# A change to a kernel

A Trainium2 kernel in raw Bass. Each change is traced through the code before it is run; then its result is given, and at the end why.

## The inputs

From the reference program:

~~~python
D_MODEL = 2048
BATCH = 1
SEQ = 256
DEPTH = 2
EXPAND = 2
D_INNER = EXPAND * D_MODEL
PLE_DIM = 256
N_MIXERS = 2
POOL_WINDOWS = (2, 4, 8, 16)
N_POOL_GROUPS = len(POOL_WINDOWS)
POOL_GROUP_DIM = D_INNER // N_POOL_GROUPS
LRU_HEADS = 16
LRU_BLOCK = D_INNER // LRU_HEADS
CONV_WIDTH = 4
LRU_C = 8.0
RMS_EPS = 1e-6
N_POOL_LAYERS = (DEPTH + 1) // 2
N_LRU_LAYERS = DEPTH // 2
MLA_HEADS = 8
MLA_NOPE = 128
MLA_ROPE = 64
MLA_QK = MLA_NOPE + MLA_ROPE
MLA_V = 128
MLA_Q_RANK = 512
MLA_KV_RANK = 512
MLA_WIDTH = MLA_HEADS * MLA_V
ROPE_THETA = 10000.0
Q_BLOCK = 128
SGU_GROUPS = 8
SGU_CHUNK = 128
SGU_WIDTH = 1024
SGU_GROUP_DIM = SGU_WIDTH // SGU_GROUPS
GLA_HEADS = 4
GLA_DK = 128
GLA_DV = 256
GLA_GATE_RANK = 16
GLA_TAU = 16.0
GLA_CHUNK = 128
GLA_WIDTH = GLA_HEADS * GLA_DV
N_BRANCH = 3
BRANCH_WIDTH = 1024
EPS = 1e-6
IN_COLS = sum(IN_SIZES)
IN_SPLITS = tuple(int(c) for c in np.cumsum(IN_SIZES)[:-1])
_drawn_inputs = setup_inputs
def setup_inputs(seed=0):
    out = dict(first_inputs(seed))
    for name, value in second_inputs(seed + 1).items():
        if name != "x":
            out[name + "_2"] = value
    return out
def setup_inputs(seed=0):
    import zlib
    import numpy as np
    out = dict(_drawn_inputs(seed))
    spreads = {}
    factors = {'conv_b': 3.203,
     'lru_ba': 8.0,
     'lru_bx': 8.0,
     'g_ple_in': 3.72,
     'norm_g_2': 8.0,
     'mla_cq_norm_2': 8.0,
     'mla_ckv_norm_2': 8.0,
     'mla_w_uq_2': 3.654,
     'mla_q_norm_2': 8.0,
     'mla_k_norm_2': 8.0,
     'sgu_v_norm_2': 8.0,
     'sgu_b_s_2': 8.0,
     'gla_w_a2_2': 5.455,
     'gla_b_a_2': 8.0,
     'gla_o_norm_2': 8.0}
    for name, (base, spread) in spreads.items():
        noise = np.random.default_rng([zlib.crc32(name.encode()), seed]).standard_normal(out[name].shape)
        drawn = base * np.exp(spread * noise) if base else spread * noise
        out[name] = __import__('jax').numpy.asarray(drawn.astype(out[name].dtype))
    for name, factor in factors.items():
        out[name] = (out[name] * factor).astype(out[name].dtype)
    return out
~~~

## The kernel

This version passes the check below. Parts that the changes do not touch are left out, as marked.

~~~python
from contextlib import ExitStack
import numpy as np
import concourse.bass as bass
from concourse import mybir
P = 128
HALF = P // 2
T = 256
D = 2048
DI = 4096
ND = D // P
NI = DI // P
PLE = 256
NP_ = PLE // P
UNIT_TILES = 8
UNIT = UNIT_TILES * P
SLOTS = 4
LOOKAHEAD = SLOTS - 1
# ... lines 18 to 20 left out
CHUNKS = ((0, 1), (1, 2), (2, 4), (4, 8), (8, 12), (12, 16))
# ... lines 22 to 26 left out
LATE_SUMS = (1, 2, 3, 4)
MIX_ORDER = (2, 1, 0)
LRU_BANKS = 6
# ... lines 30 to 36 stand in the diff
EPS = 1e-6
POOL_WINDOWS = (2, 4, 8, 16)
PAD = 16
TAPS = 4
HEADS = 16
A_HEADS, NOPE, ROPE, RANK = 8, 128, 64, 512
# ... lines 43 to 53 left out
class Product:
    def __init__(self, depth, operand):
        self.depth, self.operand = depth, operand
class Stage:
    def __init__(self, name, products, turns, readers):
        self.name, self.products, self.turns, self.readers = name, products, turns, readers
# ... lines 60 to 65 left out
        self.units = tile // UNIT_TILES
        self.width = len(products)
# ... lines 68 to 71 left out
        self.fed = name in FED
        self.by_rows = self.fed
        self.by_token = name in BY_TOKEN
    def bank(self, i, j):
        if self.fed and i < 2:
            return WIDE_BANKS[j]
# ... lines 78 to 84 stand in the diff
    def last_unit(self, i, j):
        whole = self.by_token or self.by_rows and i == 0
        return self.units - 1 if whole else self.products[j].last_unit
# ... lines 88 to 130 left out
def build(nc, weights, x_in, x_first_in, p_in, channels, inv_counts, tables, positions, w_a2, w_s, b_s, x_scratch,
          out):
    with ExitStack() as ctx:
# ... lines 134 to 138 left out
        w_hi = sb("w_hi", [P, SLOTS, UNIT], F32R)
        w_lo = sb("w_lo", [P, SLOTS, UNIT], F32R)
        sb("xs_offset", [P, 112])
        xs = sb("xs", [P, ND, 2 * T], F32R)
# ... lines 143 to 151 left out
        power = sb("power", [P, 6])
        ones_col, eps_col, eps4_col, eps128_col = (power[:, 2:3], power[:, 3:4], power[:, 1:2],
                                                   power[:, 4:5])
        chan = sb("chan", [P, N_CHANNELS])
        with ExitStack() as temps:
            taps_in = sb("taps_in", [P, 2, PAD + T], F32, temps)
            p_raw = sb("p_raw", [P, NP_, T], F32, temps)
# ... lines 159 to 168 left out
        def place(name, at, shape, dt=F32):
            with ExitStack() as over:
                if at:
                    sb(f"under_{name}", [P, int(at * 256)], F32, over)
                return sb(name, shape, dt, over)[:]
        inner, wide = place("inner", 0, [P, NI, 2 * T], F32R), place("wide", 64, [P, NI, T])
        o_buf, x_buf = wide[:, 0:ND, :], wide[:, ND:NI, :]
        gated = place("gated", 0, [P, ND, T])
        win, inv_count = place("win", 96, [P, 6, PAD + T]), place("inv_count", 103, [P, 4, PAD])
# ... lines 178 to 183 stand in the diff
        g_x, g_e = place("g_x", 16, [P, 4, T]), place("g_e", 20, [P, 4, T])
        g_d = [place("g_d0", 16, [P, 4, T]), place("g_d1", 20, [P, 4, T])]
        b_cum, g_q = place("b_cum", 24, [P, 4, T]), place("g_q", 28, [P, 4, T])
# ... lines 187 to 217 left out
        pm = ctx.enter_context(nc.psum_tensor("pm", [P, 3, 2 * T], F32))
        raw_in = [sem(f"raw_in{s}") for s in range(SLOTS)]
        hi_done, lo_done, pe_mark = sem("hi_done"), sem("lo_done"), sem("pe_mark")
        dve_read, act_read = sem("dve_read"), sem("act_read")
        act_ready, res_ready = sem("act_ready"), sem("res_ready")
# ... lines 223 to 227 left out
        p_loaded, p_hi, p_ready = sem("p_loaded"), sem("p_hi"), sem("p_ready")
        x_updated, x_hi, x_sq, xs_ready = sem("x_updated"), sem("x_hi"), sem("x_sq"), sem("xs_ready")
# ... lines 230 to 253 left out
        row_spread, row_copied = sem("row_spread"), sem("row_copied")
# ... lines 255 to 269 left out
        def stage(name, products, turns, signals, count=None, readers=None):
            s = Stage(name, products, turns, readers or "D" * len(products))
            s.layer = layer
            s.counts = {}
            s.signals, s.count = signals, count or turns * len(products)
            s.n_banks = {"lru": LRU_BANKS, "squared": ALL_BANKS, "plain": ALL_BANKS}.get(name, BANKS)
            s.by_rows = s.fed or name == "wo" or name == "squared" and layer == 1
            stages.append(s)
        for layer in range(2):
# ... lines 279 to 283 left out
            else:
                stage("conv", [Product(ND, from_xs) for _ in range(4)], NI // 4, "t q p")
                lru = []
                for h in range(4):
                    lru += [Product(2, lambda turn, k, h=h: inner[:, turn * 8 + 2 * h + k, :])
                            for _ in range(4)] + [Product(ND, from_xs) for _ in range(2)]
# ... lines 290 to 299 stand in the diff
            stage("gqk", four(), 2, "")
            stage("rope_k", [Product(ND, from_xs)], 1, "")
            stage("gv", by_token(ND, from_xs), 2, "")
# ... lines 303 to 319 left out
        unit0 = bank0 = mark0 = 0
# ... lines 321 to 354 left out
        def used_before(s, i, u):
            if u:
                return used(s, i, u - 1)
            return used(s, i - 1, s.units - 1) if i else s.mark0
        def product_end(s, i, j):
            p = s.products[j]
            if s.by_token:
                return i * len(s.marks) + (s.mark0 + len(s.marks))
            if s.fed and i < 2:
                return s.mark0 + 2 * len(s.marks)
            if s.by_rows and i == 0:
                return s.mark0 + len(s.marks)
            return i * len(s.marks) + (s.mark0 + s.marks_to(p.first_tile + p.depth))
# ... lines 368 to 370 left out
        READ = {"D": dve_read, "A": act_read}
        def read_of(s, i, j):
            e = s.readers[j]
            return READ[e], i * s.readers.count(e) + (s.read0[e] + s.readers[:j + 1].count(e))
# ... lines 375 to 381 stand in the diff
        def occupant(s, i, j):
            n, b = stages.index(s), s.bank(i, j)
            while True:
                j -= 1
                if j < 0:
                    i, j = i - 1, s.width - 1
                if i < 0:
                    n -= 1
                    if n < 0:
                        return None
                    s = stages[n]
                    i, j = s.turns - 1, s.width - 1
                if s.bank(i, j) == b:
                    return s, i, j
# ... lines 396 to 428 left out
        def _(sp):
# ... lines 430 to 443 left out
            for s in stages:
                def turn(i):
# ... lines 446 to 456 left out
        def _(pe):
            def products(s, i, ready, after, side):
                tile = 0
                for j, p in enumerate(s.products):
                    bank = product_bank(s, i, j)
                    held = occupant(s, i, j)
# ... lines 463 to 465 left out
                    while k < p.depth:
                        u, c = divmod(p.first_tile + k, UNIT_TILES)
                        n = min(p.depth - k, UNIT_TILES - c)
                        slot = (s.unit0 + u) % SLOTS
# ... lines 470 to 634 left out
            def keep_warm(count):
                for _ in range(count):
                    nc.tensor.matmul(pm[:, 0, 0:P], mean_d[:, :], mean_d[:, :], start=True, stop=True)
# ... lines 638 to 788 left out
            def attention_output(c, h):
# ... lines 790 to 794 left out
                nc.tensor.matmul(pm[:, 2, P:T], v1, probs_t[:, T:T + P], start=False, stop=True,
                                 skip_group_check=True).then_inc(att_o, 1)
            def attention(c):
# ... lines 798 to 812 left out
                for h in range(A_HEADS + 2):
                    yield 79 + 3 * h
                    if h < A_HEADS:
                        attention_scores(c, h)
                    if h >= 2:
# ... lines 818 to 823 stand in the diff
            pe.wait_ge(consts_ready, 1)
# ... lines 825 to 830 stand in the diff
                        pe.wait_ge(att_done, A_HEADS)
                    fed_turn(s, feeds, "ple" if s.name == "gate" else "enter")
# ... lines 833 to 844 left out
                elif s.name == "plain":
                    def ready(j, k):
                        if j == 0:
                            pe.wait_ge(p_ready, l * NP_ + k + 1)
# ... lines 849 to 857 left out
                if s.name in ("uq", "uk"):
                    pe.wait_ge(res_ready, ends[l, "latent"]["q"])
                for i in range(2 if s.fed else 1 if s.by_rows else 0, s.turns):
# ... lines 861 to 863 left out
                    if s.name == "pooled":
                        pe.wait_ge(tile_split, i * 8 + 8)
                    elif s.name == "lru":
# ... lines 867 to 892 stand in the diff
        @block.scalar
        def _(sc):
            def split_hi(n, slot, free):
                if n >= n_units:
                    return
                sc.wait_ge(raw_in[slot], (n - slot) * 4 + 16)
                wait(sc, pe_mark, free)
                nc.scalar.activation(w_hi[:, slot, :], raw[:, slot, :], ACT.Copy).then_inc(hi_done, 1)
            def hi_tiles(f, gain, chunk):
                k0, k1 = CHUNKS[chunk]
                if f == 0:
                    sc.wait_ge(x_first[chunk], 16)
# ... lines 905 to 911 stand in the diff
            def fetch_x(b):
                k0, k1 = CHUNKS[b]
                sc.dma_start(x_buf[:, k0:k1, :], x_in[:, k0:k1, :]).then_inc(x_first[b], 16)
            def squares(f, b):
                if f == 5 and b >= 2:
# ... lines 917 to 922 stand in the diff
            def fed_turn(s, f, gain):
                def split(u):
                    n_ = s.unit0 + u + LOOKAHEAD
                    split_hi(n_, n_ % SLOTS, used_before(s, u // s.units, u % s.units))
                if f == 0:
# ... lines 928 to 930 left out
                    for first_, (ready_, made) in enumerate(((raw_half, half_hi), (raw_in[0], hi_done))):
                        w = slice(first_ * UNIT // 2, (first_ + 1) * UNIT // 2)
                        sc.wait_ge(ready_, 16)
                        nc.scalar.activation(w_hi[:, 0, w], raw[:, 0, w], ACT.Copy).then_inc(made, 1)
# ... lines 935 to 960 left out
                    sc.wait_ge(chan_in, 16)
                elif f < 5:
# ... lines 963 to 968 stand in the diff
                    if s.name == "gate":
                        split(2)
                        hi_tiles(f, gain, 3)
# ... lines 972 to 996 left out
            def root(l, which, width=D, eps=eps_col):
                q = norms[l, which]
                sc.wait_ge(ms_ready, q + 1)
                wait(sc, rstd_ready, q)
                nc.scalar.activation(rms[:], ms_bank[:, 0:T], ACT.Sqrt, scale=D / width,
                                     bias=eps).then_inc(root_ready, 1)
            def gate_root(l):
                q = norms[l, "gate"]
# ... lines 1005 to 1012 stand in the diff
                    .then_inc(scaled, 1)
            def rope_tables():
# ... lines 1015 to 1066 left out
            def attention(c):
# ... lines 1068 to 1097 left out
                for h in range(A_HEADS + 2):
                    g = c * A_HEADS + h
                    if h >= 2:
                        yield 80 + 3 * h
                        sc.wait_ge(att_o, g - 1)
                        nc.scalar.activation(q_buf[:, h - 2, :], pm[:, 2, 0:T], ACT.Copy).then_inc(att_done, 1)
                    yield 81 + 3 * h if h else 80
                    if 1 <= h <= A_HEADS:
                        sc.wait_ge(att_turned, g)
                        nc.scalar.activation(probs_t[:], pm[:, 1, 0:3 * P], ACT.Copy).then_inc(att_pt, 1)
# ... lines 1108 to 1120 left out
            sc.wait_ge(mean_made, 1)
            nc.scalar.activation(power[:, 5:6], mean_d[:, 0:1], ACT.Copy)
            feeds = gelus = 0
# ... lines 1124 to 1129 stand in the diff
                        for m in (ND - 2, ND - 1):
                            scale_gated(feeds // 2 - 1, m)
                    fed_turn(s, feeds, f"g_pre{l}" if l < 2 and s.name != "gate" else f"g_ple_in{l}" if l < 2 else
# ... lines 1133 to 1143 left out
                if s.name == "gqk":
                    sc.wait_ge(pe_mark, s.mark0)
# ... lines 1146 to 1166 left out
                def head_root(i, h):
# ... lines 1168 to 1170 left out
                    nc.scalar.activation(m_, m_, ACT.Sqrt, scale=1.0 / 16).then_inc(lru_root, 1)
                def turn(i):
                    for u in range(s.units):
                        n_ = s.unit0 + u + LOOKAHEAD
# ... lines 1175 to 1177 left out
                        if s.name == "lru":
# ... lines 1179 to 1183 left out
                                    for j in range(2):
                                        tanh_z(*((i, h - 1) if h else (i - 1, 3)), j)
                            elif q == 2:
# ... lines 1187 to 1201 stand in the diff
                            if s.name == "squared":
                                sc.wait_ge(pe_mark, product_end(s, i_, j))
                                wait(sc, pool_done, m + (s.base["p"] - 3))
                                nc.scalar.activation(o_buf[:, m, :], product_bank(s, i_, j), ACT.Copy,
                                                     scale=col(f"g_post{l}", m))
                                nc.scalar.activation(val[:, j, :], product_bank(s, i_, j), ACT.Square)\
                                    .then_inc(act_read, 1)
# ... lines 1209 to 1211 left out
                            if s.name == "latent":
                                sc.wait_ge(*read_of(s, i_, j))
# ... lines 1214 to 1218 left out
                            if s.name == "mix_gate":
                                sc.wait_ge(pe_mark, product_end(s, i_, j))
# ... lines 1221 to 1227 left out
                                nc.scalar.activation(gate_of(j), product_bank(s, i_, j), ACT.Tanh,
                                                     scale=tok_half[:, j:j + 1]).then_inc(act_read, 1)
# ... lines 1230 to 1238 left out
                            if s.name in ("silu", "za", "zc", "zb"):
                                sc.wait_ge(*read_of(s, i_, j))
# ... lines 1241 to 1247 left out
                        if s.name == "squared" and l and i == 0 and u == 0:
                            for j in range(2):
                                tanh_z(HEADS // 4 - 1, 3, j)
# ... lines 1251 to 1266 stand in the diff
                        if s.name == "uq" and u in (2, 4):
                            gelu_tanh(1 + u // 2)
                        if s.name == "gv" and l == 2 and i == 1 and u == 4:
# ... lines 1270 to 1284 left out
                def tanh_z(i, h, j):
                    z = i * 8 + 2 * h + j
                    sc.wait_ge(*read_of(named[1, "lru"], i, 6 * h + 4 + j))
# ... lines 1288 to 1320 left out
        def _(ve):
            link = lambda ins: dve_chain.link(ve, ins)
            def split_lo(n, slot):
                if n >= n_units:
                    return
                ve.wait_ge(hi_done, n + 1)
                nc.vector.tensor_tensor(w_lo[:, slot, :], raw[:, slot, :], w_hi[:, slot, :].bitcast(F32),
                                        ALU.subtract).then_inc(lo_done, 1)
            def product(s, i, j):
                ve.wait_ge(pe_mark, product_end(s, i, j))
                return product_bank(s, i, j)
# ... lines 1332 to 1339 left out
            def update(f, chunk):
                k0, k1 = CHUNKS[chunk]
                o_ = o_buf[:, k0:k1, :]
                if f in (2, 4):
                    ve.wait_ge(scaled, (f // 2 - 1) * ND + k1)
                link(nc.vector.tensor_tensor(o_, o_, rstd_r[:, None, :].broadcast_to([P, k1 - k0, T]), ALU.mult))
                nc.vector.tensor_tensor(x_buf[:, k0:k1, :], x_buf[:, k0:k1, :], o_, ALU.add)\
                    .then_inc(x_updated, 1)
            def lead_tile(f):
                x_, t_, hi = lead[:, 0, :], lead[:, 1, :], xs[:, 0, 0:T]
                ve.wait_ge(lead_ready, f)
                ve.wait_ge(row_spread, f // 2)
                link(nc.vector.tensor_tensor(t_, t_, ms_bank[:, 0:T], ALU.mult))
                nc.vector.tensor_tensor(hi, x_, t_, ALU.add).then_inc(x_hi, 1)
                link(nc.vector.tensor_tensor(x_, x_, t_, ALU.add))
                ve.wait_ge(x_hi, f * ND + 1)
                nc.vector.tensor_tensor(xs[:, 0, T:2 * T], x_, hi.bitcast(F32), ALU.subtract).then_inc(xs_ready, 1)
            def lows(f, gain, chunk):
                for k in range(*CHUNKS[chunk]):
                    ve.wait_ge(x_hi, f * ND + k + 1)
                    nc.vector.scalar_tensor_tensor(
                        out=xs[:, k, T:2 * T], in0=x_buf[:, k, :], scalar=col(gain, k),
                        in1=xs[:, k, 0:T].bitcast(F32), op0=ALU.mult, op1=ALU.subtract)\
                        .then_inc(xs_ready, 1)
            def fed_turn(s, f, gain):
                def split(u):
                    n_ = s.unit0 + u + LOOKAHEAD
                    split_lo(n_, n_ % SLOTS)
                if f == 0:
                    ve.wait_ge(first_loaded, 16)
                    ve.wait_ge(x_hi, 1)
                    nc.vector.scalar_tensor_tensor(
                        out=xs[:, 0, T:2 * T], in0=first_in[:, 0:T], scalar=first_in[:, T:T + 1],
                        in1=xs[:, 0, 0:T].bitcast(F32), op0=ALU.mult, op1=ALU.subtract).then_inc(xs_ready, 1)
# ... lines 1374 to 1389 left out
                elif f == 5:
                    lows(f, gain, 5)
# ... lines 1392 to 1398 stand in the diff
                        update(f, 0)
                        lows(f, gain, 1)
                        update(f, 2)
                        lows(f, gain, 2)
                    if s.name == "gate":
                        update(f, 3)
# ... lines 1405 to 1411 stand in the diff
                        update(f, 3)
                        split(0)
# ... lines 1414 to 1424 left out
                for u in range(7, 2 * s.units):
                    split(u)
                    if u == (15 if f in LATE_SUMS else 14):
# ... lines 1428 to 1434 stand in the diff
                ve.wait_ge(pos_ready, 16)
                ve.wait_ge(tables_in, 16)
                ang, n_ = sq[:], acc_kv[:]
# ... lines 1438 to 1456 left out
            def gla_difference(c, n, levels):
                h, half = divmod(n, 2)
# ... lines 1459 to 1467 left out
            def gla_select(c, n):
                h, half = divmod(n, 2)
# ... lines 1470 to 1491 left out
            def gla(c):
# ... lines 1493 to 1502 left out
                x_, e_ = flat(g_x), flat(g_e)
# ... lines 1504 to 1572 left out
            def softmax_start(c, h):
                g, s_, slot = c * A_HEADS + h, att_s[h % 2], h % 2
# ... lines 1575 to 1592 left out
            def softmax_end(c, h):
                g, p_, slot = c * A_HEADS + h, probs[h % 2], h % 2
# ... lines 1595 to 1687 left out
            def window_split(m):
# ... lines 1689 to 1693 left out
                nc.vector.tensor_tensor(inner[:, m, T:2 * T], a, inner[:, m, 0:T].bitcast(F32),
                                        ALU.subtract).then_inc(tile_split, 1)
            feeds = gelus = 0
            side = None
            half_done = []
# ... lines 1699 to 1704 stand in the diff
                    if s.name != "gate" and 0 < feeds < 5:
                        gate_norm(feeds // 2 - 1)
# ... lines 1707 to 1712 left out
                def first(i, j):
                    m = i * s.width + j
                    if s.name == "conv" and m >= 2:
# ... lines 1716 to 1722 stand in the diff
                        nc.vector.tensor_tensor(win[:, j % 4, PAD:], product(s, i, j), rstd_x[:],
                                                ALU.mult).then_inc(dve_read, 1)
                    elif s.name == "pooled":
                        nc.vector.tensor_scalar(wide[:, m, :], product(s, i, j), col("pool_b", m),
                                                col("pool_scale", m), ALU.add, ALU.mult)\
                            .then_inc(dve_read, 1)
                    elif s.name in ("silu", "gate", "za", "zc", "zb", "ub", "latent"):
# ... lines 1730 to 1732 left out
                        nc.vector.tensor_tensor(v, product(s, i, j), rstd_x[:], ALU.mult)\
                            .then_inc(dve_read, 1)
                    elif s.name == "mix_gate":
                        return
                    elif s.name == "mix_branch":
                        ve.wait_ge(*read_of(stages[n - 1], 0, j))
                        if s.branch == 0:
                            wait(ve, mix_turned, mix_block(s))
                        nc.vector.scalar_tensor_tensor(
                            out=gate_of(j) if s.branch else sums_of(j), in0=gate_of(j), scalar=1.0,
                            in1=product(s, i, j), op0=ALU.add, op1=ALU.mult).then_inc(dve_read, 1)
# ... lines 1744 to 1769 left out
                    elif s.name == "conv":
                        x_ = taps_in[:, j % 2, :]
                        nc.vector.tensor_tensor(x_[:, PAD:], product(s, i, j), rstd_x[:], ALU.mult)\
                            .then_inc(dve_read, 1)
                def second(i, j):
# ... lines 1775 to 1781 left out
                    elif s.name == "conv":
                        x_, o_ = taps_in[:, j % 2, :], wide[:, m, :]
# ... lines 1784 to 1791 left out
                        ins.then_inc(res_ready, 1)
                    elif s.name == "latent":
                        ve.wait_ge(act_ready, m + (s.base["t"] + 1))
                        nc.vector.scalar_tensor_tensor(
# ... lines 1796 to 1798 left out
                            .then_inc(res_ready, 1)
                    elif s.name in ("silu", "za", "zc", "zb"):
# ... lines 1801 to 1808 left out
                        nc.vector.scalar_tensor_tensor(out=a, in0=a, scalar=0.5, in1=y[:, m, :],
                                                       op0=ALU.mult, op1=ALU.mult).then_inc(res_ready, 1)
# ... lines 1811 to 1818 stand in the diff
                        ve.wait_ge(merged_hi, 2 * block_ + half + 1)
                        nc.vector.tensor_tensor(merged[:, m:m + 2, T:2 * T],
# ... lines 1821 to 1823 left out
                def gate_last():
                    for m, dest, made in ((ND - 2, val[:, 1, :], sq_ahead), (ND - 1, val[:, 0, :], sq_last)):
# ... lines 1826 to 1828 left out
                        ve.wait_ge(res_ready, m + (s.base["q"] + 1))
                        nc.vector.tensor_tensor(dest, gated[:, m, :], gated[:, m, :], ALU.mult).then_inc(made, 1)
# ... lines 1831 to 1882 left out
                def finish_z(i, h, j):
# ... lines 1884 to 1888 left out
                    nc.vector.tensor_tensor(a, a, wide[:, z, :], ALU.mult).then_inc(res_ready, 1)
                def lru_unit(i, u):
# ... lines 1891 to 1905 left out
                    elif q == 4:
                        read_z(i, h, 1)
# ... lines 1908 to 1916 stand in the diff
                            gate_last()
                        if s.name == "uq":
# ... lines 1919 to 1948 left out
                            window_split(window_rest.pop(0))
                        if s.name == "squared" and l and i == 0 and u == 0:
                            scan(HEADS // 4 - 1, 3)
# ... lines 1952 to 1964 stand in the diff
                            update(feeds, 1)
                            lows(feeds, f"g_ple_in{l}", 0)
# ... lines 1967 to 1993 left out
        def _(gp):
# ... lines 1995 to 1999 left out
            def gla(c):
                for n in range(2 * G_HEADS):
# ... lines 2002 to 2008 left out
                    h, half = divmod(n, 2)
# ... lines 2010 to 2049 left out
            for n, s in enumerate(stages):
# ... lines 2051 to 2065 left out
                def post(i, j, group=None):
# ... lines 2067 to 2070 left out
                    if s.name == "window":
                        x_ = win[:, j % 4, :]
# ... lines 2073 to 2107 left out
                def turn(i):
# ... lines 2109 to 2129 left out
                def split_z(t):
                    for j in range(2):
                        z = 2 * t + j
                        wait(gp, pool_done, z + named[1, "lru"].base["p"])
                        gp.wait_ge(res_ready, z + (named[1, "lru"].base["q"] + 1))
                        split(inner[:, z, :], act[:, j, :])
                def gelu_inner(m):
# ... lines 2137 to 2139 left out
                    gp.wait_ge(*read_of(s, *divmod(m, s.width)))
                    wait(gp, res_ready, m + (s.base["q"] - (1 if s.by_token else 3)))
# ... lines 2142 to 2144 left out
                if s.name == "window":
                    gp.wait_ge(counts_in, 16)
                    for group in range(4):
                        def group_turn(i):
                            for j in range(4):
# ... lines 2150 to 2156 stand in the diff
                    side.run(at_unit(s, s.turns - 1, s.units - 1))
                if s.name == "mix_gate" and side is not None:
                    side.run(at_unit(s, 0, s.units - 1))
# ... lines 2160 to 2175 left out
def tiles(w):
    k, n = w.shape
    return w.reshape(k // P, P, n // P, P).transpose(2, 0, 1, 3)
# ... lines 2179 to 2182 left out
def constant_tables():
# ... lines 2184 to 2186 left out
    for level in range(LEVELS - 1):
        half = i >> level
# ... lines 2189 to 2206 left out
def kernel(**inputs):
# ... lines 2208 to 2210 left out
    parts = []
    def first_by_rows(w, n=8):
        return [w[:n].transpose(1, 0, 2, 3), w[n:]]
# ... lines 2214 to 2216 left out
    for l in range(2):
# ... lines 2218 to 2222 left out
        else:
            for h in range(HEADS):
# ... lines 2225 to 2231 stand in the diff
    part = {n: slice(starts[i], starts[i + 1]) for i, n in enumerate(names)}
    for l in range(2):
# ... lines 2234 to 2236 left out
        parts += [tiles(kr_ar), by_token(tiles(w[:, part["gv"]]))] + [tiles(w[:, part[n]]) for n in ("cq", "ckv")]
        parts.append(by_token(tiles(w[:, part["vb"]])))
        w_q = a["mla_w_uq_2"][l].reshape(RANK, A_HEADS, QK)
        half = ROPE // 2
# ... lines 2241 to 2247 left out
        gates = [by_token(g) for g in tiles(w[:, part["gate"]]).reshape(3, ND, ND, P, P)]
# ... lines 2249 to 2304 left out
~~~

## The check

Each version is built for the chip and then run in the instruction-level simulator with its race detector on. The run must end, and the outputs must be finite and agree with the reference within bounds. A version can fail by a data race, a semaphore race, a deadlock, NaN or inf, wrong values, a read of memory that it has not written, or a refusal by the build. The simulator fills memory that was never written with NaN and refuses most reads of bytes that still belong to an earlier tile. The race detector takes semaphore waits and drains, with what follows from them, as order. Queue order serves between TensorE's matmuls and transposes, except in the row-tile case below; on another engine it does not order a compute instruction's write after an earlier compute instruction's read, whatever the distance. It also counts as data races, when nothing orders them, two engines on one PSUM bank and 32-partition quadrant, reads included; two matmuls from different row tiles of one tiling mode into one bank and quadrant; and two Pool instructions in which different Q7 cores both read or both write the same 16 partitions, the cores being counted from each operand's start partition. A wait on an engine's compute instruction covers its earlier compute instructions. Most reads of SBUF or PSUM bytes last written under another tensor's name are refused, padding included.

## Change 1, to the kernel above

~~~diff
--- before.py
+++ after.py
@@ -30,7 +30,9 @@
 ALL_BANKS = 7
 WIDE_BANKS = (2, 3, 5, 6)
 NEXT_BANKS = (0, 1, 4, 2, 3, 5, 6)
-PLAIN_BANKS = (0, 4, 2, 3, 1, 5, 6)
+PLAIN_BANKS = ((0, 4, 2, 3, 1, 5, 6, 0, 4, 2, 3, 1, 5, 6, 0, 4), (0, 4, 2, 3, 1, 5, 6, 0, 2, 3, 4, 1))
+AHEAD = 4
+AHEAD_BANKS = (1, 1, 4, 4)
 WO_BANKS = (1, 2, 6, 4, 3, 0, 5, 1, 2, 6, 3, 5, 2, 4, 0, 1)
 MIX_BLOCKS = 4
 PACED = 208
@@ -78,7 +80,9 @@
         if self.fed:
             return NEXT_BANKS[((i - 2) * self.width + j) % ALL_BANKS]
         if self.name == "plain":
-            return PLAIN_BANKS[j % ALL_BANKS]
+            return PLAIN_BANKS[self.layer][j]
+        if self.name == "ahead":
+            return AHEAD_BANKS[j]
         if self.name == "wo":
             return WO_BANKS[i * self.width + j]
         return (self.bank0 + i * self.width + j) % self.n_banks
@@ -178,6 +182,8 @@
         lru_act = [place("lru_act0", 96, [P, 4, T]), place("lru_act1", 100, [P, 4, T])]
         y_abc, merged = place("y_abc", 0, [P, 24, 2 * T], F32R), place("merged", 48, [P, ND, 2 * T], F32R)
         sq_sum = place("sq_sum", 40, [P, 4, T])
+        p_split, plain_ahead = place("p_split", 104, [P, NP_, 2 * T], F32R), place("plain_ahead", 108, [P, AHEAD, T])
+        p_raw_ahead = place("p_raw_ahead", 112, [P, NP_, T])
         latent = place("latent", 32, [P, 8, 2 * T], F32R)
         pos_int = place("pos_int", 96, [P, T], mybir.dt.int32)
         gqk, g_v = place("gqk", 0, [P, 8, T]), place("g_v", 8, [P, 2, 1024])
@@ -290,10 +296,17 @@
                 stage("lru", lru, HEADS // 4, "t q p", count=NI,
                       readers="AAAADD" * 4)
             stage("squared", [Product(NI, from_inner) for _ in range(4)], ND // 4, "p", readers="AAAA")
-            stage("plain", [Product(NP_, lambda turn, k: xs[:, ND - NP_ + k, :]) for _ in range(16)], 1, "",
-                  readers="AAAD" * 4)
+            if layer == 0:
+                stage("plain", [Product(NP_, lambda turn, k: xs[:, ND - NP_ + k, :]) for _ in range(ND)], 1, "",
+                      readers="AAAD" * 4)
+            else:
+                stage("plain", [Product(NP_, lambda turn, k: p_split[:, k, :]) for _ in range(ND - AHEAD)], 1, "",
+                      readers="AAAD" * 3)
             stage("gate", [Product(ND, from_xs) for _ in range(4)], ND // 4, "t q p")
             stages[-1].counts = {"t": ND, "q": ND, "p": ND - 2}
+            if layer == 0:
+                stage("ahead", [Product(NP_, lambda turn, k: p_split[:, k, :]) for _ in range(AHEAD)], 1, "",
+                      readers="AAAA")
         for layer in (2, 3):
             by_token = lambda depth, x: [Product(4 * depth // 2, x) for _ in range(2)]
             four = lambda: [Product(ND, from_xs) for _ in range(4)]
@@ -375,7 +388,8 @@
         def read_end(s):
             return read_of(s, s.turns - 1, s.width - 1)
         def product_bank(s, i, j):
-            b, half = s.bank(i, j), slice(T, 2 * T) if s.fed and i == 1 else slice(0, T)
+            second = s.fed and i == 1 or s.name == "ahead" and j % 2
+            b, half = s.bank(i, j), slice(T, 2 * T) if second else slice(0, T)
             if s.by_token:
                 half = slice(0, 2 * T)
             return banks[:, b, half] if b < BANKS else pm[:, b - BANKS, half]
@@ -818,6 +832,29 @@
                         attention_output(c, h - 2)
                     if 1 <= h <= A_HEADS:
                         attention_turn(c, h - 1)
+            def ahead_product(s, j):
+                slot, bank = s.unit0 % SLOTS, product_bank(s, 0, j)
+                if j % 2 == 0:
+                    held = occupant(s, 0, j)
+                    if held is not None:
+                        pe.wait_ge(*read_of(*held))
+                if j == 0:
+                    pe.wait_ge(hi_done, s.unit0 + 1)
+                for k in range(NP_):
+                    if j == 0:
+                        pe.wait_ge(p_ready, NP_ + k + 1)
+                    w, x = slice((j * NP_ + k) * P, (j * NP_ + k + 1) * P), s.products[j].operand(0, k)
+                    nc.tensor.matmul(bank, w_hi[:, slot, w], x[:, 0:T], start=(k == 0 and j % 2 == 0), stop=False,
+                                     skip_group_check=True)
+                    nc.tensor.matmul(bank, w_hi[:, slot, w], x[:, T:2 * T], start=False, stop=False,
+                                     skip_group_check=True)
+                if j == 0:
+                    pe.wait_ge(lo_done, s.unit0 + 1)
+                for k in range(NP_):
+                    w, x = slice((j * NP_ + k) * P, (j * NP_ + k + 1) * P), s.products[j].operand(0, k)
+                    ins = nc.tensor.matmul(bank, w_lo[:, slot, w], x[:, 0:T], start=False, stop=(k == NP_ - 1),
+                                           skip_group_check=True)
+                ins.then_inc(pe_mark, 1)
             side = None
             pe.wait_ge(mean_made, 1)
             keep_warm(11)
@@ -825,6 +862,8 @@
             feeds = 0
             for n, s in enumerate(stages):
                 l = s.layer
+                if s.name == "ahead":
+                    continue
                 ready = after = None
                 if s.fed:
                     if l == 3:
@@ -867,26 +906,38 @@
                         pe.wait_ge(pool_done, stages[n - 1].base["p"] + i * 8 + 8)
                     products(s, i, None if i else ready, after, side)
                 if s.name == "gate":
-                    pe.wait_ge(*read_of(s, 3, 0))
-                    keep_warm(4)
+                    filled = l == 0
+                    if filled:
+                        ahead_product(named[0, "ahead"], 0)
+                    else:
+                        pe.wait_ge(*read_of(s, 3, 0))
+                        keep_warm(4)
                     pe.wait_ge(root_ready, norms[l, "gate"])
                     for j, (a, made, at) in enumerate(((acc[:, :], pool_done, s.end["p"]),
                                                        (val[:, 1, :], sq_ahead, l + 1),
                                                        (val[:, 0, :], sq_last, l + 1))):
+                        if filled and j == 2:
+                            ahead_product(named[0, "ahead"], 1)
                         pe.wait_ge(made, at)
                         for tb in range(2):
                             ins = nc.tensor.matmul(ms_bank[:, T + tb:T + tb + 1], a[:, tb * P:(tb + 1) * P],
                                                    mean_d[:, 0:1], start=(j == 0 and tb == 0),
                                                    stop=(j == 2 and tb == 1), skip_group_check=True)
                     ins.then_inc(ms_ready, 1)
-                    keep_warm(3)
+                    if filled:
+                        ahead_product(named[0, "ahead"], 2)
+                    else:
+                        keep_warm(3)
                     pe.wait_ge(rstd_ready, norms[l, "gate"] + 1)
                     for tb in range(2):
                         ins = nc.tensor.matmul(ms_bank[:, tb * P:(tb + 1) * P],
                                                rms[:, 4 + tb:5 + tb].broadcast_to([P, P]), col("ident", 0, P),
                                                start=True, stop=True, skip_group_check=True)
                     ins.then_inc(row_spread, 1)
-                    keep_warm(5)
+                    if filled:
+                        ahead_product(named[0, "ahead"], 3)
+                    else:
+                        keep_warm(5)
                 if s.name == "mix_branch" and s.block == MIX_BLOCKS - 1 and s.branch == 2:
                     assert side.finished()
                     side = None
@@ -905,7 +956,8 @@
                 elif f == 5:
                     sc.wait_ge(*read_of(named[2, "wo"], k0 // 4, 3))
                 else:
-                    sc.wait_ge(x_updated, (f - 1) * len(CHUNKS) + (chunk if f in (2, 4) and chunk == 1 else chunk + 1))
+                    before_0 = f in (2, 4) and chunk == 1 or f == 2 and chunk == 2
+                    sc.wait_ge(x_updated, (f - 1) * len(CHUNKS) + (chunk if before_0 else chunk + 1))
                 for k in range(k0, k1):
                     nc.scalar.activation(xs[:, k, 0:T], x_buf[:, k, :], ACT.Copy, scale=col(gain, k))\
                         .then_inc(x_hi, 1)
@@ -917,6 +969,8 @@
                     sc.wait_ge(sq_used, 5 * 2 + b - 1)
                 if f < 5 and b == 3:
                     sc.wait_ge(sq_used, f * 2 + 1)
+                if f == 2 and b == 0:
+                    sc.wait_ge(x_updated, (f - 1) * len(CHUNKS) + 3)
                 dest = sq_sum if f < 5 and b == 0 else act if b % 2 else val
                 nc.scalar.activation(dest[:, :, :], x_buf[:, 4 * b:4 * b + 4, :], ACT.Square)\
                     .then_inc(x_sq, 1)
@@ -963,6 +1017,9 @@
                     if s.name != "gate":
                         hi_tiles(f, gain, 1)
                         hi_tiles(f, gain, 2)
+                    if f == 2:
+                        for j in range(AHEAD // 2, AHEAD):
+                            read_ahead(j)
                     split(0)
                     squares(f, 0)
                     split(1)
@@ -1005,8 +1062,17 @@
                 sc.wait_ge(ms_ready, q + 1)
                 wait(sc, rstd_ready, q)
                 nc.scalar.activation(rms[:, 0:2], ms_bank[:, T:T + 2], ACT.Sqrt, bias=eps4_col).then_inc(root_ready, 1)
+                if l == 0:
+                    ahead = named[0, "ahead"]
+                    split_hi(ahead.unit0 + LOOKAHEAD, (ahead.unit0 + LOOKAHEAD) % SLOTS, used_before(ahead, 0, 0))
+                    for j in range(AHEAD // 2):
+                        read_ahead(j)
                 sc.wait_ge(x_hi, 2 * (l + 1) * ND + 1)
                 nc.scalar.activation(rstd_r[:], ms_bank[:, 0:T], ACT.Copy).then_inc(row_copied, 1)
+            def read_ahead(j):
+                ahead = named[0, "ahead"]
+                sc.wait_ge(pe_mark, product_end(ahead, 0, j | 1))
+                nc.scalar.activation(plain_ahead[:, j, :], product_bank(ahead, 0, j), ACT.Copy).then_inc(act_read, 1)
             def scale_gated(l, m):
                 sc.wait_ge(res_ready, m + (named[l, "gate"].base["q"] + 1))
                 nc.scalar.activation(o_buf[:, m, :], gated[:, m, :], ACT.Copy, scale=col(f"g_ple_out{l}", m))\
@@ -1124,6 +1190,8 @@
             side = None
             for n, s in enumerate(stages):
                 l = s.layer
+                if s.name == "ahead":
+                    continue
                 if s.fed:
                     if s.name != "gate" and 0 < feeds < 5:
                         gate_root(feeds // 2 - 1)
@@ -1187,15 +1255,19 @@
                                 head_decay(i, h)
                             elif q == 3:
                                 head_root(i, h)
+                        if s.name == "plain" and l and u == 0:
+                            nc.scalar.activation(power[:, 5:6], eps_col, ACT.Sqrt)
+                            root(l, "out")
                         for i_, j in events(s, i, u):
                             m = i_ * s.width + j
                             if s.name == "plain":
                                 if s.readers[j] == "D":
                                     continue
+                                m += ND - s.width
                                 sc.wait_ge(pe_mark, product_end(s, i_, j))
                                 nc.scalar.activation(gated[:, m, :], product_bank(s, i_, j), ACT.Copy)\
                                     .then_inc(act_read, 1)
-                                if j == 13:
+                                if j == s.width - 3:
                                     hi_tiles(feeds, f"g_ple_in{l}", 1)
                                     split_hi(n_, n_ % SLOTS, used_before(s, i, u))
                                 continue
@@ -1251,16 +1323,19 @@
                         if s.name == "squared" and i == 0 and u == 6:
                             sc.wait_ge(res_ready, s.base["q"])
                             sc.dma_start(x_buf, x_scratch if l else x_in).then_inc(x_loaded, 16)
-                            sc.dma_start(p_raw[:], p_in[l]).then_inc(p_loaded, 16)
-                        if s.name == "squared" and i == 1 and u == 3:
-                            sc.wait_ge(p_loaded, 16 * (l + 1))
+                            if l == 0:
+                                sc.dma_start(p_raw[:], p_in[0]).then_inc(p_loaded, 16)
+                                sc.dma_start(p_raw_ahead, p_in[1]).then_inc(p_loaded, 16)
+                        if s.name == "squared" and l == 0 and i == 1 and u == 3:
+                            sc.wait_ge(p_loaded, 32)
                             sc.wait_ge(pe_mark, s.mark0)
                             nc.scalar.activation(xs[:, ND - NP_:ND, 0:T], p_raw[:], ACT.Copy).then_inc(p_hi, 1)
-                        if s.name == "plain" and u == 1:
+                            nc.scalar.activation(p_split[:, :, 0:T], p_raw_ahead, ACT.Copy).then_inc(p_hi, 1)
+                        if s.name == "plain" and l == 0 and u == 1:
                             root(l, "out")
-                        if s.name == "plain" and u == 2:
+                        if s.name == "plain" and u == s.units - 2:
                             hi_tiles(feeds, f"g_ple_in{l}", 0)
-                        if s.name == "plain" and u == 3:
+                        if s.name == "plain" and u == s.units - 1:
                             hi_tiles(feeds, f"g_ple_in{l}", 2)
                         if s.name == "vb" and i == 1 and u in (1, 2):
                             gelu_tanh(u - 1)
@@ -1392,7 +1467,17 @@
                     for u in range(7):
                         split(u)
                 else:
-                    if s.name != "gate":
+                    if f == 2:
+                        lead_tile(f)
+                        ve.wait_ge(row_copied, f // 2)
+                        update(f, 1)
+                        update(f, 2)
+                        lows(f, gain, 1)
+                        lows(f, gain, 2)
+                        n_ = named[0, "ahead"].unit0 + LOOKAHEAD
+                        split_lo(n_, n_ % SLOTS)
+                        update(f, 0)
+                    elif s.name != "gate":
                         lead_tile(f)
                         ve.wait_ge(row_copied, f // 2)
                         update(f, 1)
@@ -1405,7 +1490,7 @@
                         split(0)
                         lows(f, gain, 3)
                         split(1)
-                        for j in (11, 15):
+                        for j in (7, 11) if s.layer else (11, 15):
                             read_plain(j)
                         split(2)
                     else:
@@ -1428,7 +1513,7 @@
                         norm(s.layer, "ple" if s.name == "gate" else "enter", rstd_x)
             def read_plain(j):
                 plain = named[s.layer, "plain"]
-                nc.vector.tensor_copy(gated[:, j, :], product(plain, 0, j)).then_inc(dve_read, 1)
+                nc.vector.tensor_copy(gated[:, j + ND - plain.width, :], product(plain, 0, j)).then_inc(dve_read, 1)
             def flat(a):
                 return a.rearrange("p a b -> p (a b)")
             def rope_angles():
@@ -1699,6 +1784,8 @@
             decay_steps = lru_decay()
             for n, s in enumerate(stages):
                 l = s.layer
+                if s.name == "ahead":
+                    continue
                 if n and s.name not in ("pooled", "lru", "squared", "uq", "uk", "uv", "mix_gate", "mix_branch", "wo"):
                     wait(ve, pool_done, s.base["p"])
                 if s.fed:
@@ -1716,7 +1803,7 @@
                         ve.wait_ge(res_ready, m + (s.base["q"] - 1))
                     v = val[:, j % 4, :]
                     if s.name == "plain":
-                        if s.readers[j] == "D" and j < 11:
+                        if s.readers[j] == "D" and j < (7 if l else 11):
                             read_plain(j)
                     elif s.name == "window":
                         wait(ve, pool_done, m + (s.base["p"] - 3))
@@ -1811,8 +1898,9 @@
                     elif s.name == "gate":
                         ve.wait_ge(act_ready, m + (s.base["t"] + 1))
                         g_ = gated[:, m, :]
-                        nc.vector.scalar_tensor_tensor(out=g_, in0=a, scalar=1.0, in1=g_, op0=ALU.add, op1=ALU.mult)\
-                            .then_inc(res_ready, 1)
+                        plain_ = plain_ahead[:, m, :] if l and m < AHEAD else g_
+                        nc.vector.scalar_tensor_tensor(out=g_, in0=a, scalar=1.0, in1=plain_, op0=ALU.add,
+                                                       op1=ALU.mult).then_inc(res_ready, 1)
                 def low_of_sums(block_):
                     for half in range(2):
                         m = block_ % MIX_BLOCKS * 4 + 2 * half
@@ -1908,9 +1996,9 @@
                 def turn(i):
                     for u in range(s.units):
                         n_ = s.unit0 + u + LOOKAHEAD
-                        if s.name == "plain" and u == 2:
+                        if s.name == "plain" and u == s.units - 2:
                             update(feeds, 2)
-                        if s.name == "plain" and u == 3:
+                        if s.name == "plain" and u == s.units - 1:
                             lows(feeds, f"g_ple_in{l}", 2)
                         gate_end = s.name == "gate" and i == 3 and u == s.units - 1
                         if gate_end:
@@ -1952,13 +2040,14 @@
                         if s.name == "squared" and l and i == 0 and u == 1:
                             finish_z(HEADS // 4 - 1, 3, 0)
                             finish_z(HEADS // 4 - 1, 3, 1)
-                        if s.name == "squared" and i == 1 and u == 3:
-                            ve.wait_ge(p_hi, l + 1)
-                            for k in range(NP_):
-                                x_ = xs[:, ND - NP_ + k, :]
-                                nc.vector.tensor_tensor(x_[:, T:2 * T], p_raw[:, k, :], x_[:, 0:T].bitcast(F32),
-                                                        ALU.subtract).then_inc(p_ready, 1)
-                        if s.name == "plain" and u == 1:
+                        if s.name == "squared" and l == 0 and i == 1 and u == 3:
+                            for made, (x_, p_) in enumerate(((xs[:, ND - NP_:ND, :], p_raw), (p_split, p_raw_ahead))):
+                                ve.wait_ge(p_hi, made + 1)
+                                for k in range(NP_):
+                                    nc.vector.tensor_tensor(x_[:, k, T:2 * T], p_[:, k, :],
+                                                            x_[:, k, 0:T].bitcast(F32),
+                                                            ALU.subtract).then_inc(p_ready, 1)
+                        if s.name == "plain" and u == (0 if l else 1):
                             ve.wait_ge(x_loaded, 16 * (l + 1))
                             norm(l, "out", rstd_r)
                             update(feeds, 0)
@@ -2150,7 +2239,7 @@
                                 post(i, j, group)
                         for i in (2 * group, 2 * group + 1):
                             group_turn(i)
-                elif s.name not in ("pooled", "plain", "rope_k", "gqk", "gv", "uq", "uk", "uv", "mix_gate", "mix_branch", "wo"):
+                elif s.name not in ("pooled", "plain", "ahead", "rope_k", "gqk", "gv", "uq", "uk", "uv", "mix_gate", "mix_branch", "wo"):
                     for i in range(s.turns):
                         turn(i)
                 if s.name in ("uq", "uk", "uv"):
@@ -2225,7 +2314,9 @@
                 parts += [tiles(a["lru_wa"][0, h]), tiles(a["lru_wx"][0, h]), w_z[2 * h:2 * h + 2]]
         w_out = tiles(a["w_out"][l])
         parts += first_by_rows(w_out, 4) if l else [w_out]
-        parts += [tiles(a["w_ple"][l])] + first_by_rows(tiles(a["w_ple_gate"][l]))
+        parts += [tiles(a["w_ple"][l])[AHEAD if l else 0:]] + first_by_rows(tiles(a["w_ple_gate"][l]))
+        if l == 0:
+            parts.append(tiles(a["w_ple"][1])[:AHEAD])
     sizes = (RANK, RANK, ROPE, 1024, 1024, 1024, 1024, 512, 512, 1024, 16, 1024, 3 * D)
     starts = np.cumsum((0,) + sizes)
     names = ("cq", "ckv", "kr", "za", "ub", "vb", "zb", "gq", "gk", "gv", "ar", "zc", "gate")
~~~

### Trace

1. Hunks, in order.
- PLAIN_BANKS becomes one tuple per layer; AHEAD = 4 and AHEAD_BANKS = (1,1,4,4) are new.
- `bank` gets cases for plain by layer and for "ahead".
- New SBUF places: p_split (104 to 108 KiB of the placed area), plain_ahead (108 to 112), p_raw_ahead (112 to 114).
- The layer-1 plain shrinks to 12 products on p_split; stage "ahead" (4 products, readers AAAA) follows gate 0.
- `product_bank` puts odd ahead products in the upper half bank.
- PE gets `ahead_product`; the PE loop skips "ahead"; gate 0 issues four ahead products, three of them where keep_warm stood.
- ACT: x_updated waits for f == 2, a wait in `squares`, `read_ahead` in `gate_root` and in the fed turn, a skip, an earlier root for layer-1 plain, shifted gated indices, both p loads in layer 0, unit numbers relative to s.units.
- DVE: order of updates for f == 2, read_plain indices, plain_ahead as gate operand, both p splits in layer 0, earlier norm.
- Pool skips "ahead". The host moves the first four w_ple[1] column tiles behind gate 0.

2. Weight stream. Stages run plain, gate, ahead in layer 0; parts run w_ple[0], gate, `tiles(a["w_ple"][1])[:AHEAD]`. In layer 1, `[AHEAD:]` gives 12 × 2 = 24 tiles, 3 units. Ahead is 8 tiles, 1 unit. Both sides agree. In `ahead_product`, `(j * NP_ + k) * P` reaches tile 7 of the unit, ending at 1024 = UNIT.

3. Is each unit split exactly once, in order? Let A be ahead's unit. Gate's last unit splits A+2. `gate_root(0)` runs split_hi on A+3, free at `used_before(ahead, 0, 0)` = ahead.mark0, so the old slot owner, gate's last unit, is used up. Conv's split(0) is A+4, free at conv.mark0, which lies after ahead's marks. DVE runs split_lo on A+3 before conv's split(0). PE adds one pe_mark per ahead product, four in all. The mark builder is left out; plain's readers wait for single products, so a mark per product end fits, and the only unit end coincides with the last one.

4. PSUM bits. j = 0 starts with start=True, clearing all of bank 1. j = 1 uses columns 256 to 511 with start=False: clear bits there, so its first matmul overwrites and the rest add. The Trainium skill allows exactly this idiom for disjoint columns after one `first_mm`. j = 2 and 3 repeat it in bank 4.

5. Can PE write a bank still being read? Gate turn 2 uses banks 0,1,4,2 and turn 3 uses 3,5,6,0. `occupant(ahead, 0, 0)` finds gate (2,1), and for j = 2 finds gate (2,2); both reads are waited for. ACT reads j = 0 only after `product_end(ahead, 0, j | 1)`, so PE has left the bank. Conv's first two turns use 2,3,5,6; turn 2 takes 0,1,4,2, and the occupants of banks 1 and 4 are ahead (0,1) and (0,3), read by ACT in order. A keep_warm in the unseen PE fed turn would write pm[:, 0]; no printed line shows one there.

6. Does the new chain deadlock? PE: ahead 0; the mean matmuls with ahead 1 before the last pair; ms_ready; ahead 2; row_spread; ahead 3. ACT: ms_ready, root, split A+3, read 0 and 1 (both already issued before ms_ready), then x_hi from lead_tile. DVE: lead_tile waits row_spread, which needs ahead 2, which needs only gate (2,2) read. ACT then reads 2 and 3 after hi_tiles 1 and 2; ahead 3 has no wait of its own. No cycle.

7. x_updated for f = 2, base 6. DVE order is update 1, 2, 0, then 3. hi_tiles chunk 1 waits 7; chunk 2, through `before_0`, waits 8. squares b = 0 reads x_buf tiles 0 to 3 and now waits 9, covering update 0. Chunk 3 waits 10. The lows wait for x_hi from ACT, which follows the updates, so DVE's own read of x_buf is ordered. DVE reaches update 0 without needing squares. This closes.

8. p data. Both DMAs raise p_loaded, and `sc.wait_ge(p_loaded, 32)` needs both in full. p_hi goes 1, 2; DVE waits `made + 1`. p_ready reaches 4: plain 0 waits 1, 2; ahead waits 3, 4; the layer-1 `l * NP_ + k + 1` gives 3, 4. p_split is written entirely, 0:T by ACT and T:2T by DVE, before PE reads it. Its F32R type is produced as in xs.

9. Layer-1 plain banks: 0,4,2,3,1,5,6,0,2,3,4,1. Reuse starts at j = 7 (after j = 0); j = 9 needs the DVE read of j = 3; j = 11 needs j = 4. Gate's fed turn takes 2,3,5,6, whose occupants 8, 9, 5, 6 are all ACT reads, so DVE may read 7 (bank 0) and 11 (bank 1) late: `(7, 11) if s.layer`. The inline read keeps `j < 7`, so j = 3. Every D product is read once.

10. Does the early root block? ACT waits ms_ready before reading plain's first products. Seven banks are distinct, so PE can run to j = 6 first; where PE's `after` issues the "out" mean is left out. DVE at u = 0 then does norm, updates 0 and 1, and lows 0, which waits for ACT's hi_tiles 0 at u = 1. ACT's events there need products no later than j = 7, whose bank ACT has freed by then; the three units of weights were split earlier. hi_tiles 1 at j = 9 waits 14, given by update 1. No cycle in the printed lines.

11. Left-out units. The split_hi at `j == s.width - 3` replaces the usual one in plain's last unit (3, now 2); the guard of the usual one is not printed.

12. Gate 1 reads plain_ahead for m < 4, else gated. Gated 4 to 15 come from `m += ND - s.width` and from `j + ND - plain.width`; tiles 0 to 3 are written before they are read. The act_ready wait is on a later ACT instruction than read_ahead, so it covers those writes. All operands start at partition 0 and are fp32 in SBUF.

13. Space and overlap. In layers 0 and 1 the printed places end at 104 (lru_act1), so 104 to 114 is clear of them. The rest of the places and the total are not printed and cannot be summed. The dummy Sqrt writes power[:, 5:6], outside the named constants.

14. Weighing up: no printed line yields a fault. The riskiest new access is ACT's read of bank 4 before conv's turn 2, closed by `occupant` returning ahead (0,3). The remaining risk lies in unseen lines: literal unit numbers, keep_warm in the fed turn, and tenants above 104. The forecast is a pass.

Verdict before the run: it passes the check (chance of passing: 75 in 100).

### Result

The version passed the check. It also gave the right result on a Trainium2 chip.

## Why change 1 passed

A near version failed with a data race:

~~~text
PsumBankConflict: PSUM bank conflict (core 0): Activation READ(pm) and the earlier PE WRITE(pm) both use PSUM bank 5, partitions 0-31, and nothing orders them: the earlier instruction is PE instruction #6300 and engine Activation is only synchronized with PE instructions through #6292.
Prior Instruction I-9399 :  PE Matmult out=[dt.float32@pm_set+256:[[1536, 128], [1, 256]]] in=[dt.float32r@p_split_set+512:[[1024, 128], [1, 256]], dt.float32r@w_lo_set+896:[[4096, 128], [1, 128]]] start_tensor_calc=False stop_tensor_calc=True tile_size=(128, 128) tile_position=(0, 0)  update:S[pe_mark]++1
[cut]
~~~

From that version to this one:

~~~diff
--- before.py
+++ after.py
@@ -1019,5 +1019,6 @@
                         hi_tiles(f, gain, 2)
                     if f == 2:
-                        read_ahead(AHEAD - 1)
+                        for j in range(AHEAD // 2, AHEAD):
+                            read_ahead(j)
                     split(0)
                     squares(f, 0)
@@ -1065,5 +1066,5 @@
                     ahead = named[0, "ahead"]
                     split_hi(ahead.unit0 + LOOKAHEAD, (ahead.unit0 + LOOKAHEAD) % SLOTS, used_before(ahead, 0, 0))
-                    for j in range(AHEAD - 1):
+                    for j in range(AHEAD // 2):
                         read_ahead(j)
                 sc.wait_ge(x_hi, 2 * (l + 1) * ND + 1)
@@ -1071,5 +1072,5 @@
             def read_ahead(j):
                 ahead = named[0, "ahead"]
-                sc.wait_ge(pe_mark, product_end(ahead, 0, j))
+                sc.wait_ge(pe_mark, product_end(ahead, 0, j | 1))
                 nc.scalar.activation(plain_ahead[:, j, :], product_bank(ahead, 0, j), ACT.Copy).then_inc(act_read, 1)
             def scale_gated(l, m):
~~~

Ahead products 2 and 3 share one PSUM bank: `AHEAD_BANKS = (1, 1, 4, 4)`, with the odd one in the upper half through `second`. Since product 3 has no wait of its own, a reader of the lower half has here also to wait for the upper product. `sc.wait_ge(pe_mark, product_end(ahead, 0, j | 1))` does so, and products 2 and 3 are read only after `hi_tiles(f, gain, 2)`.

The near version read j = 2 inside `gate_root`, after `product_end(ahead, 0, j)`. PE then issues the two row-spread matmuls and the six of product 3. The blamed write is `w_lo_set+896` into `pm_set+256`: 896 = (3·2+1)·128, the last matmul of product 3, in the upper half. PE instructions #6292 and #6300 lie eight apart, which matches 2 + 6, so #6292 is likely the end of product 2 and the read that of product 2.

The deciding rule is in the check, and the Trainium skill agrees: TensorE and ScalarE on one bank and quadrant collide even in disjoint columns. Bank 1 needs the pair wait less: products 0 and 1 precede `ms_ready`, on which ACT waits before reading them.

The skill's measurements say such a collision raises an error on the chip and mostly gives wrong data; no chip run of the near version is shown.

The trace in hindsight. The forecast was right. Step 5 decided it by quoting `product_end(ahead, 0, j | 1)`, but tested it at j = 0, where `ms_ready` already orders the pair. At j = 2 the line is essential, and step 14 ranked conv's later reuse of the bank as riskier. Steps 3, 10, 11 and 13 rested partly on left-out lines (marks, `after`, the split guard, other places), and step 5 left open a `keep_warm` in the fed turn; the pass settles these for the simulator, and the correct chip run supports it.

To carry over. When two products are packed into halves of one PSUM bank, check that each evacuation by another engine waits for the last matmul of both products, or that the second product's matmuls wait for the evacuation, especially where the second is issued after other work.
